# A change to a kernel

A Trainium2 kernel in Tile. Each change is traced through the code before it is run; then its result is given, and at the end why.

## The inputs

From the reference program:

~~~python
D_MODEL = 2048
BATCH = 1
SEQ = 256
DEPTH = 1
EPS = 1e-6
N_BRANCH = 3
BRANCH_WIDTH = D_MODEL // 4
SGU_GROUPS = 8
SGU_GROUP_DIM = BRANCH_WIDTH // SGU_GROUPS
SGU_CHUNK = 128
MOBA_HEADS = 8
MOBA_HEAD_DIM = BRANCH_WIDTH // MOBA_HEADS
MOBA_BLOCK = 256
MOBA_TOPK = 3
MOBA_QBLOCK = 64
POOL_WINDOWS = (2, 4, 8, 16)
POOL_GROUPS = 4
POOL_GROUP_DIM = BRANCH_WIDTH // POOL_GROUPS
IN_SPLIT_POINTS = tuple(BRANCH_WIDTH * i for i in range(1, 7))
IN_WIDTH = 6 * BRANCH_WIDTH + N_BRANCH * D_MODEL
D_FF = 11 * D_MODEL // 4
CONV_WIDTH = 3
N_MOD = 6
kernel_name = "hybrid_sgu_moba_pool_block"
_first_inputs = setup_inputs
_narrow_inputs = setup_inputs
~~~

The reference program's inputs, by name, type and shape:

~~~text
x: float32 [1, 256, 2048]
c: float32 [1, 2048]
g_pre_mix: float32 [1, 2048]
g_post_mix: float32 [1, 2048]
g_pre_ffn: float32 [1, 2048]
g_post_ffn: float32 [1, 2048]
w_ada: float32 [1, 2048, 12288]
b_ada: float32 [1, 12288]
w_in: float32 [1, 2048, 9216]
b_in: float32 [1, 9216]
sgu_norm_g: float32 [1, 512]
sgu_w: float32 [1, 8, 128, 128]
sgu_b: float32 [1, 8, 128]
pool_w: float32 [1, 4, 128, 128]
pool_scale: float32 [1, 512]
w_sgu_out: float32 [1, 512, 2048]
w_moba_out: float32 [1, 512, 2048]
w_pool_out: float32 [1, 512, 2048]
w_out: float32 [1, 2048, 2048]
w_up: float32 [1, 2048, 11264]
w_conv: float32 [1, 3, 11264]
b_conv: float32 [1, 11264]
w_down: float32 [1, 5632, 2048]
~~~

## The kernel

This version passes the check below.

~~~python
from collections import deque
from contextlib import ExitStack
import concourse.bass as bass
import concourse.tile as tile
from concourse import mybir
from concourse.masks import make_identity
from concourse._compat import with_exitstack
F32 = mybir.dt.float32
F32R = mybir.dt.float32r
AF = mybir.ActivationFunctionType
ALU = mybir.AluOpType
AX = mybir.AxisListType
P = 128
T = 256
D = 2048
KT = D // P
BW = 512
NH = 8
HD = 64
DFF = 11 * D // 4
NJ = DFF // BW
EPS = 1e-6
P4_BUFS = 24
RAW_BUFS = 4
HL_BUFS = 6
LOAD_AHEAD = 4
SPLIT_AHEAD = 2
SPLITS = (2, 2, 4, 4, 4)
GATES_PRE = (0, 1)
@with_exitstack
def kernel_body(
    ctx: ExitStack, tc: tile.TileContext,
    x, c, g_pre_mix, g_post_mix, g_pre_ffn, g_post_ffn, w_ada, b_ada, w_in, b_in,
    sgu_norm_g, sgu_w, sgu_b, pool_w, pool_scale, w_sgu_out, w_moba_out, w_pool_out,
    w_out, w_up, w_conv, b_conv, w_down, out,
):
    nc = tc.nc
    x, out = x[0], out[0]
    w_ada, w_in, w_out, w_up, w_down = w_ada[0], w_in[0], w_out[0], w_up[0], w_down[0]
    w_branch = (w_sgu_out[0], w_moba_out[0], w_pool_out[0])
    cp = ctx.enter_context(tc.tile_pool(name="cp", bufs=1))
    pp4 = ctx.enter_context(tc.tile_pool(name="p4", bufs=P4_BUFS))
    raws = ctx.enter_context(tc.tile_pool(name="raws", bufs=RAW_BUFS))
    hls = ctx.enter_context(tc.tile_pool(name="hls", bufs=HL_BUFS))
    accs = ctx.enter_context(tc.tile_pool(name="accs", bufs=4))
    ps_acc = ctx.enter_context(tc.tile_pool(name="ps_acc", bufs=3, space=bass.MemoryType.PSUM))
    ps_misc = ctx.enter_context(tc.tile_pool(name="ps_misc", bufs=2, space=bass.MemoryType.PSUM))
    def p4(name, shape=(4, 256), dt=F32):
        return pp4.tile([P, *shape], dt, name=name, tag="p4")
    def acc_ps(name):
        return ps_acc.tile([P, 4, 256], F32, name=name, tag="acc")
    def misc_ps(name):
        return ps_misc.tile([P, 512], F32, name=name, tag="misc")
    def row512(name):
        return accs.tile([P, 512], F32, name=name, tag="row")
    def bcast(src, off, n):
        return bass.AP(tensor=src.tensor, offset=src.offset + off, ap=[[0, P], [1, n]])
    def rows(src, off, n):
        return bass.AP(tensor=src.tensor, offset=src.offset + off, ap=[[P, n], [1, P]])
    crow = cp.tile([16, P], F32, name="crow")
    nc.sync.dma_start(crow, rows(c, 0, 16))
    xq = {}
    def load_x(q, eng):
        xq[q] = p4(f"x{q}", (2, 512))
        eng.dma_start(xq[q], x[:, q * 512:(q + 1) * 512].rearrange("(a p) n -> p a n", p=P))
    for q in range(4):
        load_x(q, nc.sync)
    t1 = cp.tile([108, P], F32, name="t1")
    t2 = cp.tile([96, P], F32, name="t2")
    nc.scalar.dma_start(t2, rows(b_ada, 0, 96))
    nc.scalar.dma_start(t1[0:16], rows(g_pre_mix, 0, 16))
    nc.scalar.dma_start(t1[16:32], rows(g_pre_ffn, 0, 16))
    nc.scalar.dma_start(t1[32:104], rows(b_in, 0, 72))
    nc.scalar.dma_start(t1[104:108], rows(pool_scale, 0, 4))
    ident = cp.tile([P, P], F32, name="ident")
    make_identity(nc, ident)
    ones = cp.tile([P, P], F32, name="ones")
    nc.vector.memset(ones, 1.0)
    inv32 = cp.tile([P, 1], F32, name="inv32")
    nc.vector.memset(inv32, 1.0 / 32.0)
    eps = cp.tile([P, 1], F32, name="eps")
    nc.vector.memset(eps, EPS)
    crow_s = cp.tile([16, P], F32, name="crow_s")
    nc.scalar.activation(crow_s, crow, AF.Silu)
    cond = cp.tile([P, 16], F32, name="cond")
    pt = misc_ps("pt_c")
    nc.tensor.transpose(pt[:, :16], crow_s, ident[:16, :16])
    nc.vector.tensor_copy(cond, pt[:, :16])
    condrep = cp.tile([P, 16, 32], F32, name="condrep")
    nc.vector.tensor_copy(condrep, cond[:, :, None].to_broadcast([P, 16, 32]))
    cols = cp.tile([P, 108], F32, name="cols")
    bada = cp.tile([P, 96], F32, name="bada")
    gpm, gpf, bin_c, psc = cols[:, 0:16], cols[:, 16:32], cols[:, 32:104], cols[:, 104:108]
    bq = cp.tile([P, 4], F32, name="bq")
    def load_cols():
        pt = misc_ps("pt_t1")
        nc.tensor.transpose(pt[:, :108], t1, ident[:108, :108])
        nc.vector.tensor_copy(cols, pt[:, :108])
        pt = misc_ps("pt_t2")
        nc.tensor.transpose(pt[:, :96], t2, ident[:96, :96])
        nc.vector.tensor_copy(bada, pt[:, :96])
        nc.vector.tensor_scalar(bq, bin_c[:, 8:12], 0.125, None, op0=ALU.mult)
    dist = cp.tile([P, 384], F32, name="dist")
    nc.gpsimd.iota(dist[:, 0:128], pattern=[[-1, 128]], base=0, channel_multiplier=1,
                   allow_small_or_imprecise_dtypes=True)
    nc.gpsimd.iota(dist[:, 128:384], pattern=[[-1, 256]], base=128, channel_multiplier=1,
                   allow_small_or_imprecise_dtypes=True)
    nc.gpsimd.affine_select(out=dist[:, 0:128], in_=dist[:, 0:128], pattern=[[-1, 128]],
                            compare_op=ALU.is_ge, fill=1.0e30, base=0, channel_multiplier=1)
    nc.gpsimd.affine_select(out=dist[:, 128:384], in_=dist[:, 128:384], pattern=[[-1, 256]],
                            compare_op=ALU.is_ge, fill=1.0e30, base=128, channel_multiplier=1)
    rcnt = cp.tile([P, 4, 16], F32, name="rcnt")
    nc.gpsimd.iota(rcnt, pattern=[[0, 4], [1, 16]], base=1, channel_multiplier=0,
                   allow_small_or_imprecise_dtypes=True)
    for gi in range(4):
        nc.vector.tensor_scalar(rcnt[:, gi], rcnt[:, gi], float(2 ** (gi + 1)), None, op0=ALU.min)
    nc.vector.reciprocal(rcnt, rcnt)
    s1 = cp.tile([P, 16], F32, name="s1")
    sh1 = cp.tile([P, 16], F32, name="sh1")
    s2 = cp.tile([P, 16], F32, name="s2")
    sh2 = cp.tile([P, 16], F32, name="sh2")
    late = {}
    def load_mix_params():
        late["bvb"] = bvb = cp.tile([P, 2, 512], F32, name="bvb")
        nc.gpsimd.dma_start(bvb[:, 0], bcast(b_in, 512, 512))
        nc.gpsimd.dma_start(bvb[:, 1], bcast(b_in, 2048, 512))
        late["sng"] = sng = cp.tile([P, 512], F32, name="sng")
        nc.gpsimd.dma_start(sng, bcast(sgu_norm_g, 0, 512))
        late["poolw"] = poolw = cp.tile([P, 4, 128], F32, name="poolw")
        nc.gpsimd.dma_start(poolw, pool_w[0].rearrange("g c d -> c g d"))
        late["bsb"] = bsb = cp.tile([P, 4, 128], F32, name="bsb")
        for half in range(2):
            nc.gpsimd.dma_start(
                bsb[half * 64:half * 64 + 64],
                bass.AP(tensor=sgu_b.tensor, offset=sgu_b.offset + half * 128,
                        ap=[[0, 64], [256, 4], [1, 128]]))
    cv = cp.tile([P, 4, 88], F32, name="cv")
    def load_conv_params():
        for i in range(4):
            t3 = row512(f"t3_{i}")
            src = rows(w_conv, i * 2 * DFF, 88) if i < 3 else rows(b_conv, 0, 88)
            nc.gpsimd.dma_start(t3[:88, :128], src)
            late["t3", i] = t3
    def conv_param_cols():
        pt = misc_ps("pt_t3")
        for i in range(4):
            nc.tensor.transpose(pt[:, i * 88:i * 88 + 88], late["t3", i][:88, :128], ident[:88, :88])
        nc.vector.tensor_copy(cv, pt[:, :352].rearrange("p (a b) -> p a b", a=4))
    def rstd_from_sums(ss, name, n=D):
        r = cp.tile([P, 2], F32, name=name)
        nc.vector.tensor_reduce(r, ss, axis=AX.X, op=ALU.add)
        nc.scalar.activation(r, r, AF.Sqrt, bias=eps, scale=1.0 / n)
        nc.vector.reciprocal(r, r)
        return r
    def sum_squares(src, ss, q):
        for tt in range(2):
            junk = row512("junk")
            nc.scalar.activation(junk, src[:, tt], AF.Square, accum_out=ss[:, tt, q:q + 1])
    def diag_of(r, name):
        d = cp.tile([P, 2, P], F32, name=name, tag="diag")
        for tt in range(2):
            nc.vector.tensor_scalar(d[:, tt], ident, r[:, tt:tt + 1], None, op0=ALU.mult)
        return d
    def scaled_transpose(xq, d, kk, name):
        pt = misc_ps(name)
        for a in range(2):
            for tt in range(2):
                nc.tensor.matmul(pt[:, a * 256 + tt * 128:a * 256 + tt * 128 + 128],
                                 xq[:, tt, (kk + a) * 128:(kk + a + 1) * 128], d[:, tt],
                                 start=True, stop=True)
        return pt
    def split_act(dst_h, dst_l, src):
        nc.scalar.activation(dst_h, src, AF.Copy)
        nc.vector.tensor_tensor(dst_l, src, dst_h.bitcast(F32), op=ALU.subtract)
    def mm_b(ps, w, act, first, last):
        n = len(w)
        for i, (wh, wl) in enumerate(w):
            xh, xl = act(i)
            for nb in range(4):
                s = slice(nb * 128, nb * 128 + 128)
                st = first and i == 0 and nb % 2 == 0
                sp = last and i == n - 1
                nc.tensor.matmul(ps[:, nb], wh[:, s], xh, start=st, stop=False, skip_group_check=True)
                nc.tensor.matmul(ps[:, nb], wh[:, s], xl, start=False, stop=False, skip_group_check=True)
                nc.tensor.matmul(ps[:, nb], wl[:, s], xh, start=False, stop=sp, skip_group_check=True)
    def mm_a(ps, w, act, first, last):
        n = len(w)
        psv = ps.rearrange("p (a b) t -> p a (b t)", a=2)
        for i, (wh, wl) in enumerate(w):
            xh, xl = act(i)
            for tt in range(2):
                s = slice(tt * 128, tt * 128 + 128)
                st = first and i == 0
                sp = last and i == n - 1
                nc.tensor.matmul(psv[:, tt], xh[:, s], wh, start=st, stop=False)
                nc.tensor.matmul(psv[:, tt], xh[:, s], wl, start=False, stop=False)
                nc.tensor.matmul(psv[:, tt], xl[:, s], wh, start=False, stop=sp)
    items = []
    side = deque()
    pending = []
    def w_item(src, k0, nk, c0, *uses):
        w = 512 * len(uses)
        items.append(dict(kind="w", src=src[k0 * P:(k0 + nk) * P, c0:c0 + w], nk=nk, w=w, use=uses))
    def load(it):
        raw = raws.tile([P, 2048], F32, name="raw", tag="raw")
        v = raw[:, :it["nk"] * it["w"]].rearrange("p (k n) -> p k n", n=it["w"])
        nc.sync.dma_start(v, it["src"].rearrange("(k p) n -> p k n", p=P))
        it["raw"] = v
    def prep(it):
        if it["kind"] == "w":
            it["hl"] = []
            for u in range(it["w"] // 512):
                cs = slice(u * 512, u * 512 + 512)
                hl = []
                for k in range(0, it["nk"], 2):
                    n = min(2, it["nk"] - k)
                    h = hls.tile([P, 2, 512], F32R, name="wh", tag="wh")
                    l = hls.tile([P, 2, 512], F32R, name="wl", tag="wl")
                    nc.scalar.activation(h[:, :n], it["raw"][:, k:k + n, cs], AF.Copy)
                    nc.vector.tensor_tensor(l[:, :n], it["raw"][:, k:k + n, cs], h[:, :n].bitcast(F32),
                                            op=ALU.subtract)
                    hl += [(h[:, a], l[:, a]) for a in range(n)]
                it["hl"].append(hl)
        elif it["kind"] == "adad":
            it["use"](it["raw"])
    def fin_col(src, scale, sec, kt0, n):
        ps = misc_ps("fin")
        for i in range(n):
            nc.tensor.matmul(ps[:, i:i + 1], src[:, i * 128:i * 128 + 128], scale,
                             start=True, stop=True)
        b = bada[:, sec * 16 + kt0:sec * 16 + kt0 + n]
        if sec in (1, 4):
            dst, g = (s1, gpm) if sec == 1 else (s2, gpf)
            d = dst[:, kt0:kt0 + n]
            nc.vector.tensor_tensor(d, ps[:, :n], b, op=ALU.add)
            nc.vector.scalar_tensor_tensor(d, d, 1.0, g[:, kt0:kt0 + n], op0=ALU.add, op1=ALU.mult)
        else:
            d = (sh1 if sec == 0 else sh2)[:, kt0:kt0 + n]
            nc.vector.tensor_tensor(d, ps[:, :n], b, op=ALU.add)
    def ada_pe(sec, kt0, n):
        w = n * P
        kc = 16
        while kc * w > 2048:
            kc //= 2
        st = {}
        res = []
        for k0 in range(0, 16, kc):
            def use(raw, k0=k0):
                if k0 == 0:
                    st["ps"] = misc_ps("gemv")
                for kk in range(kc):
                    k = k0 + kk
                    q = k % 4
                    nc.tensor.matmul(st["ps"][q * 32:q * 32 + 32, :w], condrep[:, k], raw[:, kk],
                                     start=k < 4, stop=k >= 12)
                if k0 + kc == 16:
                    r = row512("grow")
                    nc.scalar.activation(r[:, :w], st["ps"][:, :w], AF.Copy)
                    fin_col(r, inv32, sec, kt0, n)
            c0 = sec * D + kt0 * P
            res.append(dict(kind="adap", src=w_ada[k0 * P:(k0 + kc) * P, c0:c0 + w], nk=kc, w=w, use=use))
        return res
    gtg = {}
    def ada_dve(sec, cb):
        st = {}
        res = []
        row = sec in (2, 5)
        for k0 in range(0, 16, 4):
            def use(raw, k0=k0):
                if k0 == 0:
                    st["a"], st["b"] = row512("acca"), row512("accb")
                    if row:
                        nc.vector.memset(st["a"], 0.0)
                        off = sec * D + cb * 512
                        nc.gpsimd.dma_start(st["a"][0:1], bass.AP(
                            tensor=b_ada.tensor, offset=b_ada.offset + off, ap=[[0, 1], [1, 512]]))
                for kk in range(4):
                    k = k0 + kk
                    a = st["b" if k % 2 == 0 else "a"]
                    sc = cond[:, k:k + 1]
                    if k == 0 or (k == 1 and not row):
                        nc.vector.tensor_scalar(a, raw[:, kk], sc, None, op0=ALU.mult)
                    else:
                        nc.vector.scalar_tensor_tensor(a, raw[:, kk], sc, a, op0=ALU.mult, op1=ALU.add)
                if k0 == 12:
                    a = st["a"]
                    nc.vector.tensor_tensor(a, a, st["b"], op=ALU.add)
                    def fin():
                        if row:
                            ps = misc_ps("gtrow")
                            nc.tensor.matmul(ps, ones, a, start=True, stop=True)
                            g = gtg[sec, cb // 2][:, cb % 2]
                            nc.vector.tensor_tensor(g, ps, g, op=ALU.mult)
                        else:
                            fin_col(a, ones[:, 0:1], sec, cb * 4, 4)
                    side.appendleft([fin])
            c0 = sec * D + cb * 512
            res.append(dict(kind="adad", src=w_ada[k0 * P:(k0 + 4) * P, c0:c0 + 512], nk=4, w=512, use=use))
        return res
    def load_gtg(sec):
        src = g_post_mix if sec == 2 else g_post_ffn
        for h in range(2):
            t = p4(f"gtg{sec}_{h}", (2, 512))
            nc.gpsimd.dma_start(t, bcast(src, h * 1024, 1024))
            gtg[sec, h] = t
    ss1 = cp.tile([P, 2, 4], F32, name="ss1")
    xn = {}
    def x_stats():
        for q in range(4):
            sum_squares(xq[q], ss1, q)
        r = rstd_from_sums(ss1, "r1")
        d = diag_of(r, "diag1")
        for q in range(4):
            xn[q] = p4(f"xn{q}")
            for a in range(2):
                pt = scaled_transpose(xq[q], d, a * 2, "ptx")
                nc.vector.tensor_copy(xn[q][:, a * 2:a * 2 + 2].rearrange("p a t -> p (a t)"), pt)
            del xq[q]
    hh, hl = {}, {}
    def make_h(kt0, n):
        q, o = kt0 // 4, kt0 % 4
        if o == 0:
            hh[q], hl[q] = p4(f"hh{q}", dt=F32R), p4(f"hl{q}", dt=F32R)
        v = xn[q][:, o:o + n]
        for i in range(n):
            k = kt0 + i
            nc.vector.tensor_scalar(v[:, i], v[:, i], s1[:, k:k + 1], sh1[:, k:k + 1],
                                    op0=ALU.mult, op1=ALU.add)
        split_act(hh[q][:, o:o + n], hl[q][:, o:o + n], v)
    def h_of(kt0):
        return lambda i: (hh[(kt0 + i) // 4][:, (kt0 + i) % 4], hl[(kt0 + i) // 4][:, (kt0 + i) % 4])
    part = {}
    gate = {}
    def bias4(dst, src, func, col0, scale=1.0, bias=None):
        for nb in range(4):
            b = bin_c[:, col0 + nb:col0 + nb + 1] if bias is None else bias[:, nb:nb + 1]
            nc.scalar.activation(dst[:, nb], src[:, nb], func, bias=b, scale=scale)
    def v2(t):
        return t.rearrange("p (a b) t -> p a (b t)", a=2)
    def fin_block(name):
        p = part[name]
        if name == "u":
            bias4(p, p, AF.Gelu_apprx_tanh, 0)
        elif name == "v":
            nc.vector.tensor_tensor(v2(p), v2(p), late["bvb"][:, 0:1].to_broadcast([P, 2, 512]), op=ALU.add)
            nc.scalar.activation(p, p, AF.Gelu_apprx_tanh)
        elif name == "q":
            bias4(p, p, AF.Identity, 8, scale=0.125, bias=bq)
        elif name == "k":
            bias4(p, p, AF.Identity, 12)
        elif name == "a":
            nc.vector.tensor_tensor(v2(p), v2(p), late["bvb"][:, 1:2].to_broadcast([P, 2, 512]), op=ALU.add)
        elif name == "z":
            bias4(p, p, AF.Identity, 20)
    def gate_name(b, j):
        return f"g{b}{j}"
    def block_cols(name):
        if name[0] == "g":
            return 3072 + int(name[1]) * D + int(name[2]) * 512
        return 512 * "uvqkaz".index(name)
    cur = {}
    def block_use(name, kt0, nk, final, full):
        first = full and kt0 == 0 or not full
        def use(hl_):
            if first:
                cur[name] = acc_ps("ps_" + name)
            ps = cur[name]
            last = final if full else True
            (mm_a if name in "va" else mm_b)(ps, hl_, h_of(kt0), first, last)
            if not last:
                return
            def evac():
                if full:
                    g = gate[name] = p4(name)
                    b, j = int(name[1]), int(name[2])
                    bias4(g, ps, AF.Sigmoid, 24 + b * 16 + j * 4)
                    return
                if kt0 == 0:
                    part[name] = p4("part_" + name)
                    nc.scalar.activation(part[name], ps, AF.Copy)
                else:
                    nc.vector.tensor_tensor(part[name], part[name], ps, op=ALU.add)
                if final and name[0] != "g":
                    fin_block(name)
                elif final:
                    gate[name] = part[name]
            pending.append(evac)
        return use
    def block_items(names, kt0, nk, final, full):
        m = max(1, 4 // nk)
        while names:
            g = [names[0]]
            while len(g) < min(m, len(names)) and block_cols(names[len(g)]) == block_cols(g[0]) + 512 * len(g):
                g.append(names[len(g)])
            w_item(w_in, kt0, nk, block_cols(g[0]), *[block_use(x_, kt0, nk, final, full) for x_ in g])
            names = names[len(g):]
    def presplit_sigmoids(names):
        def f():
            for name in names:
                b, j = int(name[1]), int(name[2])
                bias4(gate[name], gate[name], AF.Sigmoid, 24 + b * 16 + j * 4)
        return f
    yh, yl = {}, {}
    def y_tiles(b):
        yh[b], yl[b] = p4(f"yh{b}", dt=F32R), p4(f"yl{b}", dt=F32R)
    sg = {}
    def sgu_w_load():
        sg["w"] = p4("sguw", (8, 128))
        nc.gpsimd.dma_start(sg["w"], sgu_w[0].rearrange("g t s -> t g s"))
        nc.gpsimd.affine_select(out=sg["w"], in_=sg["w"], pattern=[[0, 8], [-1, 128]],
                                compare_op=ALU.is_ge, fill=0.0, base=0, channel_multiplier=1)
    def sgu_wT():
        sg["wT"] = p4("sguwT", (8, 128))
        for h in range(2):
            pt = misc_ps("pt_w")
            for g in range(4):
                nc.tensor.transpose(pt[:, g * 128:g * 128 + 128], sg["w"][:, h * 4 + g], ident)
            nc.vector.tensor_copy(sg["wT"][:, h * 4:h * 4 + 4].rearrange("p a b -> p (a b)"), pt)
    def sgu_ln():
        gv = v2(part["v"])
        st = cp.tile([P, 2, 6], F32, name="bnst")
        mv = cp.tile([P, 2, 2], F32, name="bnmv")
        for tt in range(2):
            nc.vector.bn_stats(st[:, tt], gv[:, tt])
            nc.vector.bn_aggr(mv[:, tt], st[:, tt])
        rs = cp.tile([P, 2], F32, name="bnrs")
        nc.scalar.activation(rs, mv[:, :, 1], AF.Sqrt, bias=eps)
        nc.vector.reciprocal(rs, rs)
        nm = cp.tile([P, 2], F32, name="bnnm")
        for tt in range(2):
            nc.vector.scalar_tensor_tensor(nm[:, tt:tt + 1], mv[:, tt, 0:1], -1.0, rs[:, tt:tt + 1],
                                           op0=ALU.mult, op1=ALU.mult)
            nc.scalar.activation(gv[:, tt], gv[:, tt], AF.Identity, bias=nm[:, tt:tt + 1],
                                 scale=rs[:, tt:tt + 1])
        nc.vector.tensor_tensor(gv, gv, late["sng"][:, None, :].to_broadcast([P, 2, 512]), op=ALU.mult)
    def sgu_mix():
        vn = v2(part["v"])
        ps = acc_ps("sgu_ps")
        for cch in range(2):
            for g in range(8):
                o = (g % 2) * 64
                nc.tensor.matmul(ps[o:o + 64, g // 2, cch * 128:cch * 128 + 128],
                                 vn[:, cch, g * 64:g * 64 + 64], sg["wT"][:, g],
                                 start=True, stop=True)
        sg["ps"] = ps
    def sgu_fin():
        m = p4("sgu_m")
        for cch in range(2):
            s = slice(cch * 128, cch * 128 + 128)
            nc.vector.tensor_tensor(m[:, :, s], sg["ps"][:, :, s], late["bsb"], op=ALU.add)
        nc.vector.tensor_tensor(m, m, part["u"], op=ALU.mult)
        y_tiles(0)
        split_act(yh[0], yl[0], m)
        del part["u"], part["v"]
    pl = {}
    def pool_sums():
        z = part["z"]
        a, b = p4("pool_a"), p4("pool_b")
        src, bufs = z, (a, b)
        pl["w"] = []
        for lev in range(4):
            k = 1 << lev
            dst = bufs[lev % 2]
            nc.vector.tensor_tensor(dst[:, lev:, k:], src[:, lev:, k:], src[:, lev:, :-k], op=ALU.add)
            nc.scalar.activation(dst[:, lev:, :k], src[:, lev:, :k], AF.Copy)
            pl["w"].append(dst[:, lev])
            src = dst
        pl["p"] = b
    def pool_means():
        z = part["z"]
        hd = cp.tile([P, 4, 16], F32, name="pool_head")
        for gi in range(4):
            w = pl["w"][gi]
            nc.vector.tensor_tensor(hd[:, gi], w[:, :16], rcnt[:, gi], op=ALU.mult)
            nc.vector.scalar_tensor_tensor(w, w, 0.5 ** (gi + 1), z[:, gi], op0=ALU.mult, op1=ALU.subtract)
            nc.vector.tensor_tensor(w[:, :16], hd[:, gi], z[:, gi, :16], op=ALU.subtract)
    def pool_mm():
        ps = pl["ps"] = acc_ps("pool_ps")
        for gi in range(4):
            nc.tensor.matmul(ps[:, gi], late["poolw"][:, gi], pl["w"][gi], start=True, stop=True)
    def pool_fin():
        y = p4("pool_y")
        for gi in range(4):
            nc.vector.tensor_scalar(y[:, gi], pl["ps"][:, gi], psc[:, gi:gi + 1], None, op0=ALU.mult)
        y_tiles(2)
        split_act(yh[2], yl[2], y)
        del part["z"]
        pl.clear()
    at = {}
    def at_alloc():
        at["s1"] = [p4(f"s1_{g}") for g in range(2)]
        at["s0"] = p4("s0", (8, 128))
    def qk_of(h):
        o = (h % 2) * 64
        return part["q"][o:o + 64, h // 2], part["k"][o:o + 64, h // 2]
    def slope(h):
        return -(2.0 ** -(h + 1))
    def at_s1(g):
        ps = [misc_ps(f"at_s1_{par}") for par in range(2)]
        for i in range(2):
            for par in range(2):
                q, k = qk_of(g * 4 + i * 2 + par)
                nc.tensor.matmul(ps[par][:, i * 256:i * 256 + 256], q[:, 128:256], k, start=True, stop=True)
        for par in range(2):
            for i in range(2):
                h = i * 2 + par
                nc.vector.scalar_tensor_tensor(at["s1"][g][:, h], dist[:, 128:384], slope(g * 4 + h),
                                               ps[par][:, i * 256:i * 256 + 256], op0=ALU.mult, op1=ALU.add)
    def at_s0():
        ps = [misc_ps(f"at_s0_{par}") for par in range(2)]
        for i in range(4):
            for par in range(2):
                q, k = qk_of(i * 2 + par)
                nc.tensor.matmul(ps[par][:, i * 128:i * 128 + 128], q[:, 0:128], k[:, 0:128],
                                 start=True, stop=True)
        for par in range(2):
            for i in range(4):
                h = i * 2 + par
                nc.vector.scalar_tensor_tensor(at["s0"][:, h], dist[:, 0:128], slope(h),
                                               ps[par][:, i * 128:i * 128 + 128], op0=ALU.mult, op1=ALU.add)
    at_mx = cp.tile([P, 16], F32, name="at_mx")
    at_sm = cp.tile([P, 16], F32, name="at_sm")
    def at_max():
        for g in range(2):
            nc.vector.tensor_reduce(at_mx[:, g * 4:g * 4 + 4], at["s1"][g], axis=AX.X, op=ALU.max)
        nc.vector.tensor_reduce(at_mx[:, 8:16], at["s0"], axis=AX.X, op=ALU.max)
        nc.vector.tensor_scalar(at_mx, at_mx, -1.0, None, op0=ALU.mult)
    def at_exp(lo, hi):
        for i in range(lo, hi):
            t = at["s1"][i // 4][:, i % 4] if i < 8 else at["s0"][:, i - 8]
            nc.scalar.activation(t, t, AF.Exp, bias=at_mx[:, i:i + 1], accum_out=at_sm[:, i:i + 1])
    def at_norm():
        nc.vector.reciprocal(at_sm, at_sm)
        for i in range(16):
            t = at["s1"][i // 4][:, i % 4] if i < 8 else at["s0"][:, i - 8]
            nc.scalar.activation(t, t, AF.Copy, scale=at_sm[:, i:i + 1])
    def at_pt_alloc():
        at["pt0"] = [p4(f"pt0_{g}") for g in range(2)]
        at["pt1"] = p4("pt1", (8, 128))
    def at_pt0(h0):
        pt = misc_ps("at_pt0")
        for i in range(2):
            h = h0 + i
            nc.tensor.transpose(pt[:, i * 256:i * 256 + 128], at["s0"][:, h], ident)
            nc.tensor.transpose(pt[:, i * 256 + 128:i * 256 + 256], at["s1"][h // 4][:, h % 4, 0:128], ident)
        nc.scalar.activation(at["pt0"][h0 // 4][:, h0 % 4:h0 % 4 + 2].rearrange("p a b -> p (a b)"),
                             pt, AF.Copy)
    def at_pt1(h0):
        pt = misc_ps("at_pt1")
        for i in range(4):
            h = h0 + i
            nc.tensor.transpose(pt[:, i * 128:i * 128 + 128], at["s1"][h // 4][:, h % 4, 128:256], ident)
        nc.scalar.activation(at["pt1"][:, h0:h0 + 4].rearrange("p a b -> p (a b)"), pt, AF.Copy)
    def at_pv(h0):
        va = v2(part["a"])
        if h0 == 0:
            y_tiles(1)
        ps = misc_ps("at_pv")
        for i in range(4):
            h = h0 + i
            o = (h % 2) * 64
            c0 = (i // 2) * 256
            nc.tensor.matmul(ps[o:o + 64, c0:c0 + 256], va[:, 0, h * 64:h * 64 + 64],
                             at["pt0"][h // 4][:, h % 4], start=True, stop=False)
            nc.tensor.matmul(ps[o:o + 64, c0 + 128:c0 + 256], va[:, 1, h * 64:h * 64 + 64],
                             at["pt1"][:, h], start=False, stop=True)
        nb = h0 // 2
        split_act(yh[1][:, nb:nb + 2].rearrange("p a b -> p (a b)"),
                  yl[1][:, nb:nb + 2].rearrange("p a b -> p (a b)"), ps)
    def at_done():
        at.clear()
        del part["q"], part["k"], part["a"]
    mh, ml = {}, {}
    def branch_item(b, j):
        def use(w):
            ps = acc_ps("ps_br")
            mm_b(ps, w, lambda i: (yh[b][:, i], yl[b][:, i]), True, True)
            def evac():
                g = gate[gate_name(b, j)]
                nc.vector.tensor_tensor(g, g, ps, op=ALU.mult)
                if b:
                    g0 = gate[gate_name(0, j)]
                    nc.vector.tensor_tensor(g0, g0, g, op=ALU.add)
                    del gate[gate_name(b, j)]
                if b == 2:
                    mh[j], ml[j] = p4(f"mh{j}", dt=F32R), p4(f"ml{j}", dt=F32R)
                    split_act(mh[j], ml[j], g0)
                    del gate[gate_name(0, j)]
            pending.append(evac)
        w_item(w_branch[b], 0, 4, j * 512, use)
    ss2 = cp.tile([P, 2, 4], F32, name="ss2")
    ss3 = cp.tile([P, 2, 4], F32, name="ss3")
    ss4 = cp.tile([P, 2, 4], F32, name="ss4")
    yg = {}
    x2 = {}
    def out_item(n, kc):
        def use(w):
            if kc == 0:
                cur["o"] = acc_ps("ps_out")
            ps = cur["o"]
            mm_a(ps, w, lambda i: (mh[kc][:, i], ml[kc][:, i]), kc == 0, kc == 3)
            if kc == 3:
                def evac():
                    yg[n] = p4(f"yg{n}", (2, 512))
                    nc.vector.tensor_tensor(yg[n], v2(ps), gtg[2, n // 2][:, n % 2:n % 2 + 1]
                                            .to_broadcast([P, 2, 512]), op=ALU.mult)
                    sum_squares(v2(ps), ss2, n)
                pending.append(evac)
        w_item(w_out, kc * 4, 4, n * 512, use)
    def residual():
        r = rstd_from_sums(ss2, "r2")
        for n in range(4):
            x2[n] = xq[n]
        for tt in range(2):
            for n in range(4):
                nc.vector.scalar_tensor_tensor(x2[n][:, tt], yg[n][:, tt], r[:, tt:tt + 1], x2[n][:, tt],
                                               op0=ALU.mult, op1=ALU.add)
                junk = row512("junk2")
                nc.scalar.activation(junk, x2[n][:, tt], AF.Square, accum_out=ss3[:, tt, n:n + 1])
        r = rstd_from_sums(ss3, "r3")
        late["d2"] = diag_of(r, "diag2")
        yg.clear()
    def make_h2(q):
        hh[q], hl[q] = p4(f"h2h{q}", dt=F32R), p4(f"h2l{q}", dt=F32R)
        hf = p4(f"h2f{q}")
        for a in range(2):
            pt = scaled_transpose(x2[q], late["d2"], a * 2, "ptx2")
            for i in range(2):
                o = a * 2 + i
                k = q * 4 + o
                src = pt[:, i * 256:i * 256 + 256]
                nc.scalar.activation(hf[:, o], src, AF.Identity, scale=s2[:, k:k + 1], bias=sh2[:, k:k + 1])
                nc.scalar.activation(hh[q][:, o], src, AF.Identity, scale=s2[:, k:k + 1], bias=sh2[:, k:k + 1])
                nc.vector.tensor_tensor(hl[q][:, o], hf[:, o], hh[q][:, o].bitcast(F32), op=ALU.subtract)
    zc = {}
    ah, al = {}, {}
    y2 = {}
    def up_item(j, half, kc):
        c0 = half * DFF + j * 512
        key = (j, half)
        def use(w):
            if kc == 0:
                cur[key] = acc_ps("ps_up")
            if j == 0 and half == 0:
                make_h2(kc)
            ps = cur[key]
            mm_b(ps, w, h_of(kc * 4), kc == 0, kc == 3)
            if kc == 3:
                del cur[key]
                def conv(nb):
                    def f():
                        if nb == 0:
                            zc[key] = p4(f"zc{half}")
                        z = zc[key]
                        m = half * (NJ * 4) + j * 4 + nb
                        nc.scalar.activation(z[:, nb], ps[:, nb], AF.Identity, scale=cv[:, 2, m:m + 1],
                                             bias=cv[:, 3, m:m + 1])
                        nc.vector.scalar_tensor_tensor(z[:, nb, 1:], ps[:, nb, :-1], cv[:, 1, m:m + 1],
                                                       z[:, nb, 1:], op0=ALU.mult, op1=ALU.add)
                        nc.vector.scalar_tensor_tensor(z[:, nb, 2:], ps[:, nb, :-2], cv[:, 0, m:m + 1],
                                                       z[:, nb, 2:], op0=ALU.mult, op1=ALU.add)
                        if nb == 3 and half == 0:
                            nc.scalar.activation(z, z, AF.Gelu_apprx_tanh)
                        if nb == 3 and half == 1:
                            g = zc.pop((j, 0))
                            nc.vector.tensor_tensor(z, g, z, op=ALU.mult)
                            ah[j], al[j] = p4("ah", dt=F32R), p4("al", dt=F32R)
                            split_act(ah[j], al[j], z)
                            del zc[key]
                    return f
                side.append([conv(0), conv(1)])
                side.append([conv(2), conv(3)])
        w_item(w_up, kc * 4, 4, c0, use)
    def down_item(j, n):
        def use(w):
            ps = acc_ps("ps_dn")
            mm_a(ps, w, lambda i: (ah[j][:, i], al[j][:, i]), True, True)
            def evac():
                if j == 0:
                    y2[n] = p4(f"y2_{n}", (2, 512))
                    nc.scalar.activation(y2[n], v2(ps), AF.Copy)
                else:
                    nc.vector.tensor_tensor(y2[n], y2[n], v2(ps), op=ALU.add)
                if j == NJ - 1:
                    sum_squares(y2[n], ss4, n)
                    nc.vector.tensor_tensor(y2[n], y2[n], gtg[5, n // 2][:, n % 2:n % 2 + 1]
                                            .to_broadcast([P, 2, 512]), op=ALU.mult)
                if n == 3:
                    del ah[j], al[j]
            pending.append(evac)
        w_item(w_down, j * 4, 4, n * 512, use)
    def finish():
        r = rstd_from_sums(ss4, "r4")
        for n in range(4):
            for tt in range(2):
                nc.vector.scalar_tensor_tensor(x2[n][:, tt], y2[n][:, tt], r[:, tt:tt + 1], x2[n][:, tt],
                                               op0=ALU.mult, op1=ALU.add)
                (nc.sync if tt else nc.scalar).dma_start(
                    out[tt * P:(tt + 1) * P, n * 512:(n + 1) * 512], x2[n][:, tt])
    def call(fn):
        items.append(dict(kind="call", use=fn))
    def mix(a, b):
        global_n = len(a)
        res, bi = [], 0
        for i, it in enumerate(a):
            res.append(it)
            want = (i + 1) * len(b) // global_n
            res += b[bi:want]
            bi = want
        return res + b[bi:]
    def take_items(fn):
        n = len(items)
        fn()
        res = items[n:]
        del items[n:]
        return res
    pre = list("uvqkaz") + [gate_name(b, j) for b in range(3) for j in GATES_PRE]
    starts = [sum(SPLITS[:i]) for i in range(len(SPLITS))]
    call(load_cols)
    call(x_stats)
    items += ada_pe(1, 0, SPLITS[0]) + ada_pe(0, 0, SPLITS[0])
    call(lambda: make_h(0, SPLITS[0]))
    for i, n in enumerate(SPLITS):
        final = i == len(SPLITS) - 1
        def blocks(names):
            block_items(names, starts[i], n, final, False)
        if not final:
            k2, n2 = starts[i + 1], SPLITS[i + 1]
            items += mix(take_items(lambda: blocks(pre)), ada_pe(1, k2, n2) + ada_pe(0, k2, n2))
            call(lambda k2=k2, n2=n2: make_h(k2, n2))
            if i == 0:
                call(load_mix_params)
                call(sgu_w_load)
        else:
            blocks(pre[:6])
            call(lambda: side.extend([
                [sgu_wT], [sgu_ln, pool_sums], [sgu_mix, at_alloc], [sgu_fin, lambda: at_s1(0)],
                [lambda: at_s1(1)], [at_s0], [pool_means], [at_max, lambda: at_exp(0, 16), pool_mm],
                [pool_fin, at_norm], [at_pt_alloc, lambda: at_pt0(0), lambda: at_pt0(2)],
                [lambda: at_pt0(4), lambda: at_pt0(6)], [lambda: at_pt1(0), lambda: at_pt1(4)],
                [lambda: at_pv(0)], [lambda: at_pv(4)], [at_done],
                [presplit_sigmoids([gate_name(b, j) for j in GATES_PRE for b in range(3)])],
            ]))
            blocks(pre[6:])
    rest = [j for j in range(4) if j not in GATES_PRE]
    def gate_full(j):
        for b in range(3):
            for kc in range(4):
                block_items([gate_name(b, j)], kc * 4, 4, kc == 3, True)
    def phase_mix():
        for j in rest[:-1]:
            gate_full(j)
        for j in list(GATES_PRE) + rest[:-1]:
            for b in range(3):
                branch_item(b, j)
        gate_full(rest[-1])
        for b in range(3):
            branch_item(b, rest[-1])
    ada2 = []
    for sec in (4, 3, 2):
        for cb in range(4):
            ada2 += ada_dve(sec, cb)
    main = take_items(phase_mix)
    wo = take_items(lambda: [out_item(n, kc) for n in range(4) for kc in range(4)])
    main = main + wo
    merged = mix(main[:-3], ada2)
    call(lambda: side.append([lambda: load_gtg(2)]))
    pos = next(i for i, it in enumerate(merged) if it is wo[0])
    merged.insert(pos, dict(kind="call", use=lambda: (load_conv_params(), [load_x(q, nc.gpsimd) for q in range(4)])))
    merged.insert(pos + 4, dict(kind="call", use=conv_param_cols))
    items += merged + main[-3:]
    call("flush")
    call(residual)
    def up_block(j):
        for half in range(2):
            for kc in range(4):
                up_item(j, half, kc)
    def down_block(j):
        for n in range(4):
            down_item(j, n)
    def ffn():
        up_block(0)
        for j in range(1, NJ):
            up_block(j)
            down_block(j - 1)
        down_block(NJ - 1)
    ff = take_items(ffn)
    ada3 = []
    for cb in range(4):
        ada3 += ada_dve(5, cb)
    ff.insert(8, dict(kind="call", use=lambda: load_gtg(5)))
    items += ff[:12] + mix(ff[12:80], ada3) + ff[80:]
    call("flush")
    call(finish)
    stream = [it for it in items if it["kind"] != "call"]
    state = {"l": 0, "p": 0, "u": 0}
    def flush():
        for f in pending:
            f()
        pending.clear()
    for it in items:
        if it["kind"] == "call":
            if it["use"] == "flush":
                flush()
                while side:
                    for f in side.popleft():
                        f()
            else:
                it["use"]()
            continue
        u = state["u"]
        while state["l"] < min(len(stream), u + LOAD_AHEAD + 1):
            load(stream[state["l"]])
            state["l"] += 1
        while state["p"] < min(len(stream), u + SPLIT_AHEAD + 1):
            prep(stream[state["p"]])
            state["p"] += 1
        flush()
        if it["kind"] == "w":
            for f, hl_ in zip(it["use"], it["hl"]):
                f(hl_)
        elif it["kind"] == "adap":
            it["use"](it["raw"])
        it.pop("hl", None)
        it.pop("raw", None)
        state["u"] += 1
        if it["kind"] == "w" and side:
            for f in side.popleft():
                f()
_INS = ['x', 'c', 'g_pre_mix', 'g_post_mix', 'g_pre_ffn', 'g_post_ffn', 'w_ada', 'b_ada', 'w_in', 'b_in',
        'sgu_norm_g', 'sgu_w', 'sgu_b', 'pool_w', 'pool_scale', 'w_sgu_out', 'w_moba_out', 'w_pool_out',
        'w_out', 'w_up', 'w_conv', 'b_conv', 'w_down']
_OUTS = [((1, 256, 2048), 'float32')]
def kernel(**inputs):
    import numpy as _np
    import concourse.bacc as _bacc
    import concourse.tile as _tile
    from concourse import mybir as _mybir
    from concourse.bass_utils import run_bass_kernel_spmd as _run
    nc = _bacc.Bacc("TRN2", target_bir_lowering=False, num_devices=1)
    arrays, args = {}, []
    for name in _INS:
        a = _np.ascontiguousarray(inputs[name])
        arrays[f"in_{name}_dram"] = a
        args.append(nc.dram_tensor(f"in_{name}_dram", a.shape, _mybir.dt.from_np(a.dtype), kind="ExternalInput").ap())
    for i, (shape, dtype) in enumerate(_OUTS):
        dt = _mybir.dt.from_np(_np.dtype(dtype))
        args.append(nc.dram_tensor(f"out_{i}_dram", shape, dt, kind="ExternalOutput").ap())
    with _tile.TileContext(nc) as tc:
        kernel_body(tc, *args)
    r = _run(nc, [arrays], core_ids=[0])
    got = tuple(r.results[0][f"out_{i}_dram"] for i in range(len(_OUTS)))
    return got[0]
~~~

## The check

Each version is built for the chip and then run in the instruction-level simulator with its race detector on. The run must end, and the outputs must be finite and agree with the reference within bounds. A version can fail by a data race, a semaphore race, a deadlock, NaN or inf, wrong values, a read of memory that it has not written, or a refusal by the build. The simulator fills memory that was never written with NaN and refuses most reads of bytes that still belong to an earlier tile. Tile gives a tile its slot at its first write; tiles of one tag take their slots in the order in which the code first writes them, while other ready work may be reordered; a deadlock over slots is found when the kernel is built. The race detector takes semaphore waits and drains, with what follows from them, as order. Queue order serves between TensorE's matmuls and transposes, except in the row-tile case below; on another engine it does not order a compute instruction's write after an earlier compute instruction's read, whatever the distance. It also counts as data races, when nothing orders them, two engines on one PSUM bank and 32-partition quadrant, reads included; two matmuls from different row tiles of one tiling mode into one bank and quadrant; and two Pool instructions in which different Q7 cores both read or both write the same 16 partitions, the cores being counted from each operand's start partition. A wait on an engine's compute instruction covers its earlier compute instructions. Most reads of SBUF or PSUM bytes last written under another tensor's name are refused, padding included.

## Change 1, to the kernel above

~~~diff
--- before.py
+++ after.py
@@ -20,13 +20,16 @@
 DFF = 11 * D // 4
 NJ = DFF // BW
 EPS = 1e-6
-P4_BUFS = 24
+P4_BUFS = 23
 RAW_BUFS = 4
 HL_BUFS = 6
 LOAD_AHEAD = 4
 SPLIT_AHEAD = 2
 SPLITS = (2, 2, 4, 4, 4)
 GATES_PRE = (0, 1)
+ADA2 = tuple((sec, cb) for sec in (4, 3, 2) for cb in range(4))
+ADA2_PE = ()
+ADA2_CUTS = (0, 0)
 @with_exitstack
 def kernel_body(
     ctx: ExitStack, tc: tile.TileContext,
@@ -300,7 +303,7 @@
     def load_gtg(sec):
         src = g_post_mix if sec == 2 else g_post_ffn
         for h in range(2):
-            t = p4(f"gtg{sec}_{h}", (2, 512))
+            t = cp.tile([P, 2, 512], F32, name=f"gtg{sec}_{h}", tag=f"gtg{h}")
             nc.gpsimd.dma_start(t, bcast(src, h * 1024, 1024))
             gtg[sec, h] = t
     ss1 = cp.tile([P, 2, 4], F32, name="ss1")
@@ -716,6 +719,9 @@
         return res
     pre = list("uvqkaz") + [gate_name(b, j) for b in range(3) for j in GATES_PRE]
     starts = [sum(SPLITS[:i]) for i in range(len(SPLITS))]
+    ada2 = []
+    for i, (sec, cb) in enumerate(ADA2):
+        ada2 += ada_pe(sec, cb * 4, 4) if i in ADA2_PE else ada_dve(sec, cb)
     call(load_cols)
     call(x_stats)
     items += ada_pe(1, 0, SPLITS[0]) + ada_pe(0, 0, SPLITS[0])
@@ -726,12 +732,19 @@
             block_items(names, starts[i], n, final, False)
         if not final:
             k2, n2 = starts[i + 1], SPLITS[i + 1]
-            items += mix(take_items(lambda: blocks(pre)), ada_pe(1, k2, n2) + ada_pe(0, k2, n2))
+            extra = []
+            if i == len(SPLITS) - 2:
+                extra = ada2[:ADA2_CUTS[0]]
+                del ada2[:ADA2_CUTS[0]]
+            items += mix(take_items(lambda: blocks(pre)), ada_pe(1, k2, n2) + ada_pe(0, k2, n2) + extra)
             call(lambda k2=k2, n2=n2: make_h(k2, n2))
+            if i == 1:
+                call(lambda: load_gtg(2))
             if i == 0:
                 call(load_mix_params)
                 call(sgu_w_load)
         else:
+            pos = len(items)
             blocks(pre[:6])
             call(lambda: side.extend([
                 [sgu_wT], [sgu_ln, pool_sums], [sgu_mix, at_alloc], [sgu_fin, lambda: at_s1(0)],
@@ -742,6 +755,9 @@
                 [presplit_sigmoids([gate_name(b, j) for j in GATES_PRE for b in range(3)])],
             ]))
             blocks(pre[6:])
+            n1 = ADA2_CUTS[1]
+            items[pos:] = mix(items[pos:], ada2[:n1])
+            del ada2[:n1]
     rest = [j for j in range(4) if j not in GATES_PRE]
     def gate_full(j):
         for b in range(3):
@@ -756,15 +772,10 @@
         gate_full(rest[-1])
         for b in range(3):
             branch_item(b, rest[-1])
-    ada2 = []
-    for sec in (4, 3, 2):
-        for cb in range(4):
-            ada2 += ada_dve(sec, cb)
     main = take_items(phase_mix)
     wo = take_items(lambda: [out_item(n, kc) for n in range(4) for kc in range(4)])
     main = main + wo
     merged = mix(main[:-3], ada2)
-    call(lambda: side.append([lambda: load_gtg(2)]))
     pos = next(i for i, it in enumerate(merged) if it is wo[0])
     merged.insert(pos, dict(kind="call", use=lambda: (load_conv_params(), [load_x(q, nc.gpsimd) for q in range(4)])))
     merged.insert(pos + 4, dict(kind="call", use=conv_param_cols))
~~~

### Trace

1. The hunks in order.
 - Constants: `P4_BUFS` 24→23; new `ADA2`, `ADA2_PE = ()`, `ADA2_CUTS = (0, 0)`.
 - `load_gtg`: its two [P, 2, 512] F32 tiles leave tag "p4" for pool `cp`, tags `gtg0`/`gtg1`, one slot each.
 - `ada2` is built earlier, from `ADA2`.
 - Split loop: `extra`, `ada2[:0]`, and `load_gtg(2)` called at i == 1.
 - Final split: `items[pos:] = mix(items[pos:], ada2[:0])`.
 - The old `ada2` build and the old `side.append` of `load_gtg(2)` go away.

2. Is the work list still the same? `ADA2` runs through sections 4, 3, 2 with cb 0..3, and `i in ADA2_PE` is false for all 12, so `ada_dve` is called 12 times with the old arguments. It returns four dicts per call and adds nothing to `items`. Both cuts are 0, so `extra` is empty, and `mix(a, [])` returns `a` in order, calls included. `ada2` keeps 48 entries for `merged`. The later `pos = next(...)` overwrites the new `pos`. Item order is as before except for the load call.

3. Is `gtg[2, h]` written before it is read? The DMA is now traced after the second split. The first reader is the section-2 `fin`, in `merged`, through `gtg[sec, cb // 2][:, cb % 2]`; shape (2, 512) is unchanged and the DMA fills both halves. The name and bytes are those of one tile, so Tile tracks the dependency.

4. Do `gtg5_0` and `gtg5_1` wait for ever on the single slots? Last readers of the section-2 tiles are the `out_item` evacuations, flushed before `residual`. `load_gtg(5)` is item 8 of `ff`, later. Section-5 `ada3` is mixed from `ff[12:80]`, later again. The slots turn over in code order.

5. Space, since two 4096-byte tiles enter `cp` and only one p4 slot leaves: net +4096 bytes per partition. Rotating pools:
 - p4: 23 × 4096 = 94208.
 - raws: 4 × 8192 = 32768.
 - hls: tags "wh" and "wl", 2 × 6 × 4096 = 49152.
 - accs: 4 × 2048 = 8192.
 - Sum: 184320.

6. Pool `cp`, every tag one slot:
 - `crow`, `t1`, `t2`, `ident`, `ones`, `crow_s`: 6 × 512 = 3072.
 - `cond` 64, `condrep` 2048, `cols` 432, `bada` 384, `bq` 16: 2944.
 - `dist` 1536, `rcnt` 256, `s1`/`sh1`/`s2`/`sh2` 256: 2048.
 - `bvb` 4096, `sng` 2048, `poolw` 2048, `bsb` 2048: 10240.
 - `cv` 1408, "diag" 1024, `pool_head` 256: 2688.
 - `inv32`, `eps` 8; `ss1`..`ss4` 128; `at_mx`, `at_sm` 128; `r1`..`r4` 32; `bnst` 48, `bnmv` 16, `bnrs` 8, `bnnm` 8: 376.
 - `gtg0`, `gtg1`: 8192.
 - Sum: 29560, before padding of small tiles.

7. Total: 184320 + 29560 = 213880 bytes. The Trainium skill's SBUF page gives 224 KiB active per partition less a 16 KiB descriptor scratch, about 208 KiB, which is 212992. The new total is 888 bytes above, and padding only adds. The old total was 188416 + 21368 = 209784, which fits with 3208 to spare. So the change crosses the stated limit. That figure is given as approximate, so the rest of the trace still counts.

8. Do 23 p4 slots suffice apart from space? In the split phase the peak is at `make_h(12, 4)`: `xn3`, eight `hh`/`hl`, twelve `part`, `sguw` = 22. Fits. After `sgu_wT`, `pool_a` and `pool_b` bring it to 23.

9. At `at_s1(1)`: eight `hh`/`hl`, six gate parts, q, k, a, z, two pool tiles, `yh0`, `yl0`, `s1_0` = 23, and `s1_1` wants a 24th. Does it hang? `pool_means` needs no p4 slot and is the last reader of z. It can run ahead, so z's slot serves `s1_1`. Then the `at_s0` matmuls release q and k. This one closes.

10. Next the pt tiles. `blocks(pre[6:])` gives six w items (m = 1), which pop side entries 1 to 6; the first four w items of `merged` pop entries 7 to 10. After entry 10: eight `hh`/`hl`, six gates, a, `yh0`, `yl0`, `yh2`, `yl2`, `s1_0`, `s1_1`, `s0`, `pt0_0` = 23. Gate "g02" is evacuated at the next flush (`g = gate[name] = p4(name)`), before entry 11 writes `pt0_1`.

11. "g02" waits for `s0`. The transposes of `at_pt0(4)` and `at_pt0(6)` finish `s0`'s reads and take both "misc" slots, so "g02" gets `s0`'s slot and 23 are live again. `pt0_1` now needs a slot. `s1_0` is freed only by `at_pt1(0)`, whose transposes need a "misc" slot, and both are held until they are copied into `pt0_1`.
 `pt0_0` and a need `at_pv`, hence `pt1`, behind `pt0_1` in tag order. The gates and `hh` need branches or `gate_full(3)`, behind `yh1`. With 24 slots `pt0_1` takes `s0`'s slot while "g02" has the 24th, so only the new count closes this cycle.

12. New operands: `gtg` is read by VectorE from SBUF, as before. Its only writer is the Pool-queue DMA. Nothing illegal there.

13. Weighing. There are two faults, both on every schedule and both met in the build: SBUF demand of 213880 bytes against about 212992, and a slot cycle among "p4" and "misc" around `pt0_1`. Allocation refusal comes from the sizes alone and ranks first if the limit is exactly 208 KiB; if the builder has slightly more room, the deadlock follows. The forecast is that the build refuses the kernel for lack of space, with the slot deadlock as the close alternative.

Verdict before the run: the build refuses it (chance of passing: 6 in 100).

### Result

The version was refused by the build.

~~~text
ValueError: Not enough space for pool "accs" with 8 kb per partition, max_allocated=0 in MemoryType.SB. There was 6.71875 kb per partition left
  Pool allocated at kernel.py:48
  line 861, in kernel: kernel_body(tc, *args)
~~~

## Trying a fix

Step 7 found it: "accs" is the last SBUF pool and needs 8192 bytes; 6.71875 kb is 6880, short by 1312, namely 888 plus 424, likely padding. Steps 10 and 11 also make `P4_BUFS = 23` a fault. One buffer fewer in `hls` pays for both.

~~~diff
--- before.py
+++ after.py
@@ -21,7 +21,7 @@
 NJ = DFF // BW
 EPS = 1e-6
-P4_BUFS = 23
+P4_BUFS = 24
 RAW_BUFS = 4
-HL_BUFS = 6
+HL_BUFS = 5
 LOAD_AHEAD = 4
 SPLIT_AHEAD = 2
~~~

`hls` gives back 8192 bytes and "p4" takes 4096, so 10976 bytes are left for the 8192 of "accs". The 24 slots carry fewer tiles than in the passing kernel. The new risk is "wh" and "wl": three items prepared ahead want six tiles each, so the sixth waits for matmuls traced later. Those matmuls need nothing from that tile, so no cycle should form. Chance of passing: 88 in 100.

The patched version passed the check.

The build now fits every pool and the run passes (simulator only, not a chip): a cure. 8192 bytes come from one "wh" and one "wl" buffer, giving up some room to prepare weights ahead and the smaller "p4" pool; `load_gtg` keeps its new tiles. `RAW_BUFS = 3` would free as much, untested. The statement before the patch that steps 10 and 11 "also make `P4_BUFS = 23` a fault" is unproven: no run reached slot scheduling with 23.

## Why change 1 failed

The rule that decides the case is that all SBUF pools open at the same time must together fit the partition. It comes from the message; the size of the limit comes from the SBUF page of the Trainium skill. Before the change 4096 fewer bytes were asked for, which left 2784 to spare. Of the 424 bytes, rounding each tile of `cp` up to 32 bytes gives 264; 160 stays untraced.

On a chip. The build refuses this version, so no program exists and nothing reaches a chip.

The trace in hindsight. Steps 5 to 7 decided it, and by the real cause. Recounted, 184320 and 29560 stand, and 213880 is a sound lower bound.

Step 7's "3208 to spare" is false: the message implies 2784 for the earlier kernel. Its "888 bytes above" was the unpadded excess, with padding announced. The result settles that the approximate limit does bind.

Step 12's "Its only writer is the Pool-queue DMA" is false too: the `fin` of `ada_dve` writes the tile in place with `nc.vector.tensor_tensor(g, ps, g, op=ALU.mult)`, before and after the change alike. It has no part in the refusal.

Steps 8 to 11 were not tested, since the build stopped at pool allocation. The deadlock of step 11, and step 13's "on every schedule" for it, remain unconfirmed. The patched version builds with 24 slots, which agrees with step 11's remark on that count and says nothing about 23.

To carry over. When tiles move from a rotating pool to single-slot tags, add the bytes entering against the slots removed, and sum every SBUF pool open at the same time, with small-tile padding, against about 208 KiB per partition. A total a few hundred bytes above the limit unpadded can only get worse.
